# A change to a kernel

A Trainium2 kernel in Tile. Each change is traced through the code before it is run; then its result is given, and at the end why.

## The inputs

From the reference program:

~~~python
D_MODEL = 1024
BATCH = 1
SEQ = 256
DEPTH = 1
GRID_W = 64
CTX_LEN = 256
HEAD_DIM = 64
ATT_HEADS = 8
ATT_KV_HEADS = 2
ATT_GROUPS = ATT_HEADS // ATT_KV_HEADS
ATT_DIM = ATT_HEADS * HEAD_DIM
KV_DIM = ATT_KV_HEADS * HEAD_DIM
WINDOW = 128
BLOCK = 128
ROPE_BASE = 10000.0
ATT_SCALE = HEAD_DIM ** -0.5
NEG_INF = -1e30
RWKV_HEADS = 8
RWKV_DIM = RWKV_HEADS * HEAD_DIM
DECAY_LORA = 64
ICL_LORA = 64
GATE_LORA = 128
GN_EPS = 64e-5
N_EXPERTS = 32
TOP_K = 4
D_EXPERT = D_MODEL
SWIGLU_LIMIT = 7.0
SWIGLU_ALPHA = 1.702
MOE_BLOCK = 128
RMS_EPS = 1e-6
ATT_COLS = ATT_DIM + 2 * KV_DIM
RWKV_SIZES = (RWKV_DIM, RWKV_DIM, RWKV_DIM, DECAY_LORA, DECAY_LORA, ICL_LORA, ICL_LORA, GATE_LORA)
RWKV_COLS = sum(RWKV_SIZES)
RWKV_OFFSETS = tuple(int(o) for o in np.cumsum(RWKV_SIZES)[:-1])
GATE_COLS = 2 * D_MODEL
PROJ_COLS = ATT_COLS + RWKV_COLS + GATE_COLS
F32 = jnp.float32
kernel_name = 'hybrid_gqa_rwkv7_moe_diffusion_layer'
~~~

The reference program's inputs, by name, type and shape:

~~~text
x: float32 [1, 256, 1024]
c: float32 [1, 1024]
ctx: float32 [1, 256, 1024]
c_ctx: float32 [1024]
w_ada: float32 [1, 1024, 6144]
b_ada: float32 [1, 6144]
g_pre_mix: float32 [1, 1024]
g_post_mix: float32 [1, 1024]
g_pre_ffn: float32 [1, 1024]
g_post_ffn: float32 [1, 1024]
w_in: float32 [1, 1024, 4736]
b_in: float32 [1, 4736]
mu_prev: float32 [1, 1920]
mu_next: float32 [1, 1920]
att_sinks: float32 [1, 8]
w0_f: float32 [1, 512]
w0_b: float32 [1, 512]
w2_f: float32 [1, 64, 512]
w2_b: float32 [1, 64, 512]
a0_f: float32 [1, 512]
a0_b: float32 [1, 512]
a2_f: float32 [1, 64, 512]
a2_b: float32 [1, 64, 512]
g2: float32 [1, 128, 512]
k_k: float32 [1, 512]
k_a: float32 [1, 512]
r_k: float32 [1, 8, 64]
ln_x_w: float32 [1, 512]
ln_x_b: float32 [1, 512]
w_up_att: float32 [1, 512, 1024]
w_up_rwkv: float32 [1, 512, 1024]
w_out: float32 [1, 1024, 1024]
w_router: float32 [1, 1024, 32]
b_router: float32 [1, 32]
w_gate_up: float32 [1, 32, 1024, 2048]
b_gate_up: float32 [1, 32, 2048]
w_down: float32 [1, 32, 1024, 1024]
b_down: float32 [1, 32, 1024]
~~~

## The kernel

This version passes the check below. Parts that the changes do not touch are left out, as marked.

~~~python
import math
from contextlib import ExitStack
import concourse.bass as bass
import concourse.tile as tile
from concourse import mybir
from concourse._compat import with_exitstack
F32 = mybir.dt.float32
I32 = mybir.dt.int32
AF = mybir.ActivationFunctionType
ALU = mybir.AluOpType
PSUM = bass.MemoryType.PSUM
AX = mybir.AxisListType
D = 1024
T = 256
NE = 32
# ... lines 16 to 22 left out
SLOT = 64
SPILL = True
K0, WL, AL, R0, V0, GL, KA, VA, Q0, G0 = 0, 4, 5, 6, 10, 14, 15, 16, 17, 22
NT_IN = 38
_PC = {}
def _layout():
    o = 0
    for name, n in (("c", 16), ("bada", 16), ("gpre", 8), ("rb", 15), ("mup", 15), ("mun", 15),
                    ("qb", 4), ("kb", 1), ("w0", 8), ("a0", 8), ("kk", 4), ("ka", 4), ("rk", 4),
                    ("lnw", 4), ("lnb", 4), ("gb", 16)):
# ... lines 33 to 35 left out
NPC = _layout()
CO = {}
def _clayout():
    o = 0
    for name, n in (("bones", 128), ("cen", 128), ("rot", 128), ("cos", 256), ("sin", 256),
                    ("am0", 128), ("am1", 128), ("sm0", 128), ("sm1", 128), ("scan", 512)):
# ... lines 42 to 48 stand in the diff
NCO = _clayout()
@with_exitstack
def kernel_body(ctx: ExitStack, tc: tile.TileContext, A, out, dbg=None, stop=None):
    nc = tc.nc
    PE, V, S, G = nc.tensor, nc.vector, nc.scalar, nc.gpsimd
    dma = nc.sync.dma_start
    def mm(o, lhsT, rhs, start=True, stop=True):
        PE.matmul(o, lhsT, rhs, start=start, stop=stop)
    def show(name, ap):
        if dbg is not None and name in dbg:
            dma(dbg[name], ap)
    psum = ctx.enter_context(tc.tile_pool(name="psum", bufs=1, space=PSUM))
    heap = ctx.enter_context(tc.tile_pool(name="heap", bufs=1))
    work = ctx.enter_context(tc.tile_pool(name="work", bufs=1))
    keep = ctx.enter_context(tc.tile_pool(name="keep", bufs=1))
    dram = ctx.enter_context(tc.tile_pool(name="dram", bufs=1, space=bass.MemoryType.DRAM))
    banks = {"pm": 4, "pf": 2, "pa": 2}
    works = {"wz": 4, "we": 5}
    def view(t, shape, p0=0):
        n = 1
        for d in shape[1:]:
            n *= d
        v = t[p0:p0 + shape[0], 0:n]
        if len(shape) == 3:
            v = v.rearrange("p (a b) -> p a b", b=shape[2])
        elif len(shape) == 4:
            v = v.rearrange("p (a b c) -> p a b c", b=shape[2], c=shape[3])
        return v
    def bank(tag, shape=(128, 512)):
        return view(psum.tile([128, 512], F32, tag=tag, name=tag, bufs=banks[tag]), shape)
    def U(slot, name, shape=(128, 2048)):
        return view(heap.tile([128, 2048], F32, tag="u" + slot, name=name), shape)
    def W(tag, name, shape):
        return view(work.tile([128, 520], F32, tag=tag, name=name, bufs=works[tag]), shape)
    def small(name, n, bufs=2):
        return work.tile([128, n], F32, tag=name, name=name, bufs=bufs)
    cst2 = keep.tile([128, NCO - 2048], F32, name="cst2")
    pc = keep.tile([128, NPC], F32, name="pc")
    dma(pc, A["pcol"])
    dma(cst2, A["cst"][:, 2048:])
    xin = []
    for i in range(2):
        t = U(("a3", "a4")[i], "xin", (128, 2, D))
# ... lines 92 to 101 stand in the diff
        t = cst
        if o >= 2048:
            t, o = cst2, o - 2048
        return t[:, o + a:o + (n if b is None else b)]
    def P(name, i=0, n=None):
        o, m = _PC[name]
        return pc[:, o + i:o + i + (1 if n is None else n)]
    ident = C("ident")
    silu = keep.tile([128, 8, 2], F32, name="silu")
    cT = keep.tile([128, 8, 32], F32, name="cT")
    G.memset(cT, 0.0)
    cv = P("c", 0, 16).rearrange("p (k r) -> p k r", r=2)
    S.activation(silu, cv, AF.Tanh, scale=0.5)
    V.tensor_scalar(silu, silu, 1.0, 0.5, op0=ALU.add, op1=ALU.mult)
    V.tensor_tensor(cT[:, :, 0:2], silu, cv, op=ALU.mult)
    def rms_scale(src, slot):
        junk = U(slot, "junk", (128, D))
        ss = small("ss", 1, 4)
        S.activation(junk, src, AF.Square, accum_out=ss)
        V.tensor_scalar(ss, ss, 1.0 / D, RMS_EPS, op0=ALU.mult, op1=ALU.add)
        S.activation(ss, ss, AF.Sqrt)
        V.reciprocal(ss, ss)
        return ss
    hTs = [U(f"h{i}", f"hT{i}", (128, 4, 512)) for i in range(2)]
    def hT(k):
        return hTs[k // 4][:, k % 4, :]
    for i in range(4):
        rs = rms_scale(xin[i], "a5")
        V.tensor_scalar(xin[i], xin[i], rs, None, op0=ALU.mult)
    for k in range(8):
        tp = bank("pm", (128, 4, 128))
        for i in range(4):
            PE.transpose(tp[:, i, :], xin[i][:, k * 128:(k + 1) * 128], ident)
        if k % 2:
# ... lines 136 to 187 stand in the diff
    V.tensor_tensor(c0, P("mup", 0, 15), P("mun", 0, 15), op=ALU.add)
    V.tensor_scalar(c0, c0, -1.0, 1.0, op0=ALU.mult, op1=ALU.add)
    V.tensor_tensor(bc0, P("rb", 0, 15), c0, op=ALU.mult)
    V.tensor_scalar(hw0, P("w0", 0, 8), 0.5, None, op0=ALU.mult)
    V.tensor_scalar(ha0, P("a0", 0, 8), 0.5, None, op0=ALU.mult)
    V.tensor_scalar(hka, P("ka", 0, 4), 0.5, None, op0=ALU.mult)
    V.tensor_scalar(oka, P("ka", 0, 4), -0.5, 1.0, op0=ALU.mult, op1=ALU.add)
    V.tensor_scalar(nkkc, P("kk", 0, 4), -1.0, None, op0=ALU.mult)
    V.tensor_scalar(qb8, P("qb", 0, 4), ATT_SCALE, None, op0=ALU.mult)
    hgb = keep.tile([128, 16], F32, name="hgb")
    V.tensor_scalar(hgb, P("gb", 0, 16), 0.5, None, op0=ALU.mult)
    sinks = keep.tile([128, 8], F32, name="sinks")
    dma(sinks, A["sinks"].partition_broadcast(128))
    bvr = keep.tile([128, 128], F32, name="bvr")
    dma(bvr, A["bv"].partition_broadcast(128))
# ... lines 203 to 209 stand in the diff
        u = W("wz", "zu", (128, 512))
        psv = ps.rearrange("p (s t) -> p s t", t=256)
        uv = u[:, 0:n].rearrange("p (s t) -> p s t", t=256)
        S.activation(zp[:, 0:ns, 1:257], psv, AF.Identity, bias=P("rb", ti))
        S.activation(uv, psv, AF.Identity, bias=bc0[:, ti:ti + 1], scale=c0[:, ti:ti + 1])
        V.scalar_tensor_tensor(uv, zp[:, 0:ns, 0:256], P("mup", ti), uv, op0=ALU.mult, op1=ALU.add)
        V.scalar_tensor_tensor(dst.rearrange("p (s t) -> p s t", t=256), zp[:, 0:ns, 2:258], P("mun", ti), uv,
                               op0=ALU.mult, op1=ALU.add)
    kf, nkk = U("a3", "kf", (128, 4, 512)), U("a4", "nkk", (128, 4, 512))
    misc = U("a2", "thal", (128, 4, 512))
    th, al, gl = misc[:, 0], misc[:, 1], misc[:, 2, 0:256]
    rks = U("a5", "rks", (128, 2, 4, 256))
    rf, ksum = rks[:, 0], rks[:, 1]
# ... lines 223 to 241 stand in the diff
    bkt0 = [U(f"b{d}", f"bkt0{d}", (128, 8, 4, 64)) for d in range(2)]
    dr_ch = dram.tile([2, 4, 128, 4, 448], F32, name="drch")
    dr_m = [dram.tile([2, 64, 8, 4, 64], F32, name=f"dm{s}") for s in range(2)]
    nfeat = [0]
    def chunks(t):
        return t.rearrange("p (c t) -> p c t", t=64)
    def feat(j, d):
        dp = slice(d * 64, d * 64 + 64)
# ... lines 250 to 253 left out
        bk = [view(fac[:, q * 512:(q + 1) * 512], (128, 4, 128)) for q in range(2)]
        a0 = view(fac[:, 1024:1280], (128, 4, 64))
        ax = view(fac[:, 1280:1792], (128, 4, 128))
        ps = bank("pm")
        mm(ps, lora[dp, 0, j * 128:(j + 1) * 128], th[dp])
        tm = U("t0", "tm", (128, 4, 512))
        ld, cb, ti, kfac = (tm[:, q] for q in range(4))
        S.activation(ld, ps, AF.Tanh, scale=0.5, bias=hw0[:, d * 4 + j:d * 4 + j + 1])
# ... lines 262 to 270 left out
        S.activation(Ei, chunks(cb), AF.Exp, scale=-1.0)
# ... lines 272 to 277 left out
        ps = bank("pm")
        mm(ps, lora[dp, 1, j * 128:(j + 1) * 128], al[dp])
        S.activation(ti, ps, AF.Tanh, scale=0.5, bias=ha0[:, d * 4 + j:d * 4 + j + 1])
        S.activation(kfac, ti, AF.Identity, scale=hka[:, j:j + 1], bias=oka[:, j:j + 1])
# ... lines 282 to 296 left out
        for par in range(2):
            pr = slice(par * 64, par * 64 + 64)
# ... lines 299 to 318 left out
        for par in range(2):
            dma(dr_m[1][d, :, 2 * j + par], xt[0:64, :, par * 128:par * 128 + 64])
        for par in range(2):
            pr = slice(par * 64, par * 64 + 64)
# ... lines 323 to 332 left out
        ps = bank("pm", (128, 256))
# ... lines 334 to 336 left out
    qT = view(qkv[:, 0:1024], (128, 4, 256))
    kT = qkv[:, 1024:1536]
    vt = view(qkv[:, 1536:2048], (128, 4, 128))
    def rope(raw, dst):
        ps = bank("pf", (128, 256))
# ... lines 342 to 345 left out
        V.tensor_tensor(dst, dst, t, op=ALU.add)
    def att_keys():
        ps = proj(KA, 512)
        kraw = W("wz", "kraw", (128, 512))
        S.activation(kraw, ps, AF.Identity, bias=P("kb"))
        rope(kraw[:, 0:256], kT[:, 0:256])
        G.tensor_copy(kT[:, 256:512], kraw[:, 256:512])
    def att_values():
        w = load_in(VA)
        ps = bank("pf", (128, 4, 128))
        for i in range(4):
            for k in range(8):
                mm(ps[:, i, :], hT(k)[:, i * 128:(i + 1) * 128], w[:, k, :], k == 0, k == 7)
        V.tensor_tensor(vt, ps, bvr.unsqueeze(1).to_broadcast([128, 4, 128]), op=ALU.add)
    def att_queries(j):
        ps = proj(Q0 + j, 256)
        qraw = W("wz", "qraw", (128, 256))
        S.activation(qraw, ps, AF.Identity, bias=qb8[:, j:j + 1], scale=ATT_SCALE)
        rope(qraw, qT[:, j, :])
    def gate_low():
        shifted(GL, 256, gl)
        S.activation(gl, gl, AF.Tanh, scale=0.5)
        V.tensor_scalar(gl, gl, 0.5, 0.5, op0=ALU.mult, op1=ALU.add)
    shifted(R0, 256, rf[:, 0])
    shifted(V0, 512, vf[:, 0])
    feat(0, 0)
    shifted(R0 + 1, 256, rf[:, 1])
    feat(0, 1)
    shifted(V0 + 1, 512, vf[:, 1])
    feat(1, 0)
    shifted(R0 + 2, 256, rf[:, 2])
    feat(1, 1)
    shifted(V0 + 2, 512, vf[:, 2])
    feat(2, 0)
    shifted(R0 + 3, 256, rf[:, 3])
    feat(2, 1)
    shifted(V0 + 3, 512, vf[:, 3])
# ... lines 383 to 388 stand in the diff
        mm(ps, lora[:, 2, j * 128:(j + 1) * 128], gl)
        S.activation(ggate[:, j, :], ps, AF.Copy)
    for par in range(2):
        G.tensor_copy(LCl[:, :, par:8:2, :].rearrange("p d j c -> p j d c"), LCP[par * 64:par * 64 + 64])
    def token_values(s, slot):
        cb0 = 4 - 4 * s
        xu = U(slot, f"xu{s}", (128, 8, 4, 64))
        for c2 in range(2):
            ps = bank("pm", (128, 4, 128))
            for j in range(4):
                PE.transpose(ps[:, j, :], vf[:, j, (cb0 + 2 * c2) * 64:(cb0 + 2 * c2 + 2) * 64], ident)
# ... lines 400 to 403 left out
    def inverse(s, slots):
        t1 = U(slots[0], "Mu").rearrange("l (m s t) -> l m s t", m=2, t=32)
# ... lines 406 to 428 left out
    def join(s, dx, slots):
# ... lines 430 to 434 left out
        for d in range(2):
# ... lines 436 to 438 left out
            l0, r0 = d * 64 + d * 32, d * 32
# ... lines 440 to 458 left out
    rows = [slice(0, 64), slice(64, 128)]
    yb = U("a4", "yb", (128, 2, 4, T))
    yT, attT = yb[:, 0], yb[:, 1]
    seen = set()
    def chain_step(s, i, fac, xu, Tt, nxt, first, last):
        cb0 = 4 - 4 * s
        cs = (i, 3 - i)
        x0 = [xu[0:64, :, c, :] for c in cs]
# ... lines 467 to 475 left out
        ex = [None, None]
# ... lines 477 to 497 left out
        def write():
            tile_n, cols_n = nxt
            for d in range(2):
                dst = tile_n[0:64, :, cols_n[d], :]
# ... lines 502 to 509 left out
        if s == 1:
            yp = bank("pm", (128, 2, 4, 64))
            for d in range(2):
                for h in range(8):
                    j, par = divmod(h, 2)
                    pr = rows[par]
                    _, _, rside, r = fac(d, h)
# ... lines 517 to 538 left out
    def fac1(ct):
        def f(d, h):
            j, par = divmod(h, 2)
# ... lines 542 to 553 left out
    for j in range(4):
        ps = bank("pm", (128, 256))
        mm(ps, C("cen"), yT[:, j])
        cen = W("we", "cen", (128, 256))
        S.activation(cen, ps, AF.Copy)
        sq = W("we", "gsq", (128, 256))
        V.tensor_tensor(sq, cen, cen, op=ALU.mult)
        ps2 = bank("pm", (128, 256))
        mm(ps2, C("bones"), sq)
        V.tensor_scalar(sq, ps2, 1.0 / 64, GN_EPS, op0=ALU.mult, op1=ALU.add)
        S.activation(sq, sq, AF.Sqrt)
        V.reciprocal(sq, sq)
        V.scalar_tensor_tensor(cen, cen, P("lnw", j), sq, op0=ALU.mult, op1=ALU.mult)
# ... lines 567 to 617 stand in the diff
        sg = U(("a6", "a1")[b], f"sg{b}", (128, 8, 256))
        for i in range(8):
            ps = proj(G0 + 8 * b + i, 256)
            S.activation(sg[:, i], ps, AF.Tanh, bias=hgb[:, 8 * b + i:8 * b + i + 1], scale=0.5)
            G.tensor_scalar(sg[:, i], sg[:, i], 0.5, 0.5, op0=ALU.mult, op1=ALU.add)
        gates.append(sg)
    wu = [U(("w0", "w1", "h0", "h1")[i], f"wu{i}", (128, 2, 1024)) for i in range(4)]
    for i in range(4):
        dma(wu[i], A["wup"][:, 2 * i:2 * i + 2])
    mg_t = U("a2", "merged", (128, 8, 256))
    for b in range(2):
        src = (attT, yT)[b]
        for t in range(8):
            ps = bank("pf", (128, 256))
            for k in range(4):
                mm(ps, wu[2 * b + k // 2][:, k % 2, t * 128:(t + 1) * 128], src[:, k], k == 0, k == 3)
            if b == 0:
                V.tensor_tensor(mg_t[:, t], ps, gates[0][:, t], op=ALU.mult)
            else:
# ... lines 637 to 674 stand in the diff
    x2t = U("q0", "x2", (128, 2, D))
    dma(x2t, A["xc"][0:T].rearrange("(i p) d -> p i d", p=128))
    hft = U("a3", "hf", (128, 2, D))
    x2 = [x2t[:, i] for i in range(2)]
    hf = [hft[:, i] for i in range(2)]
    for i in range(2):
        mx = [bank("pm") for _ in range(2)]
        ss = small("ssm", 2)
        for h in range(2):
            for k in range(8):
                mm(mx[h], mg_t[:, k, i * 128:(i + 1) * 128], wo[k // 2][:, k % 2, h * 512:(h + 1) * 512], k == 0, k == 7)
            S.activation(W("wz", "mj", (128, 512)), mx[h], AF.Square, accum_out=ss[:, h:h + 1])
# ... lines 687 to 689 left out
        V.reciprocal(ss[:, 0:1], ss[:, 0:1])
        for h in range(2):
            hs = slice(h * 512, h * 512 + 512)
            t = W("wz", "mx", (128, 512))
            V.scalar_tensor_tensor(t, mx[h], ss[:, 0:1], Gm[:, hs], op0=ALU.mult, op1=ALU.mult)
            V.tensor_tensor(x2[i][:, hs], x2[i][:, hs], t, op=ALU.add)
        rs = rms_scale(x2[i], "a5")
        V.scalar_tensor_tensor(hf[i], x2[i], rs, Af, op0=ALU.mult, op1=ALU.mult)
        V.tensor_tensor(hf[i], hf[i], Sf, op=ALU.add)
# ... lines 699 to 712 stand in the diff
            for k in range(4):
                PE.transpose(ps[:, k, :], hf[i][:, (4 * q + k) * 128:(4 * q + k + 1) * 128], ident)
            S.activation(hfT[i][:, 4 * q:4 * q + 4], ps, AF.Copy)
# ... lines 716 to 739 stand in the diff
            mm(ps, ones, mask[:, 0], True, False)
        mm(ps, C("tri"), mask[:, i], i == 0, True)
        V.scalar_tensor_tensor(posm[:, i], ps, 1.0, mask[:, i], op0=ALU.add, op1=ALU.mult)
        V.tensor_scalar(posm[:, i], posm[:, i], -1.0, None, op0=ALU.add)
# ... lines 744 to 754 stand in the diff
    dma(bgu, A["bgu"])
# ... lines 756 to 770 stand in the diff
        for i in range(2):
            o3, g3 = (t[:, i].rearrange("p (n s) -> p n s", s=SLOT) for t in (oh, og))
            pm = posm[:, i, e:e + n]
            if base:
                pb = small("pb", 4)
                V.tensor_scalar(pb[:, 0:n], pm, -float(base), None, op0=ALU.add)
                pm = pb[:, 0:n]
            V.tensor_tensor(o3, iota.unsqueeze(1).to_broadcast([128, n, SLOT]),
                            pm.unsqueeze(2).to_broadcast([128, n, SLOT]), op=ALU.is_equal)
            G.tensor_tensor(g3, o3, gate[:, i, e:e + n].unsqueeze(2).to_broadcast([128, n, SLOT]), op=ALU.mult)
        return oh, og
    def gather(oh, n, dst):
        w = n * SLOT
        per = 512 // w
        for k0 in range(0, 8, per):
            ps = bank("pa", (128, per, w))
            for k in range(per):
# ... lines 788 to 794 stand in the diff
                for h in range(2):
                    c = m * 1024 + h * 512
                    mm(gu[m][h * 64:h * 64 + 64], xT[:, k], wg[k][:, c:c + 512], k == 0, k == 7)
        gus = [W("wz", f"gus{m}", (128, 512)) for m in range(2)]
        S.activation(gus[0], gu[0], AF.Copy)
        V.tensor_copy(gus[1], gu[1])
        fT = []
        for m in range(2):
            ps = bank("pf", (128, 4, 128))
            for b in range(4):
                PE.transpose(ps[:, b, :], gus[m][:, b * 128:(b + 1) * 128], ident)
            t = W("wz", f"f{m}", (128, 8, 64))
            V.tensor_tensor(t, ps.rearrange("p b (h s) -> p (b h) s", h=2),
                            bgu[:, m, e].unsqueeze(2).to_broadcast([128, 8, 64]), op=ALU.add)
            fT.append(t)
        g, u = fT
        V.tensor_scalar(g, g, LIMIT, None, op0=ALU.min)
        V.tensor_scalar(u, u, LIMIT, -LIMIT, op0=ALU.min, op1=ALU.max)
        sg = W("wz", "sgm", (128, 8, 64))
        S.activation(sg, g, AF.Tanh, scale=0.5 * ALPHA)
# ... lines 815 to 820 stand in the diff
                k = hh * 4 + b
                for n in range(2):
                    ro = (n ^ par) * 64
                    mm(dn[ro:ro + 64], hT[:, b, hh], wd[k // 2][:, k % 2, n * 512:(n + 1) * 512],
                       b == 0 and hh == 0, b == 3 and hh == 1)
        pr = slice(par * 64, par * 64 + 64)
        for n in range(2):
            ro = (n ^ par) * 64
            S.activation(yt[n][pr], dn[ro:ro + 64], AF.Copy, scale=0.5)
    def combine(og, cols, rows, yt, W):
        ps = bank("pf", (128, 2, 128))
        for i in range(2):
            PE.transpose(ps[0:rows, i], og[:, i, cols], ident)
        gt = W("wz", "gt", (128, 2, 128))
        S.activation(gt[0:rows], ps[0:rows], AF.Copy)
        for i in range(2):
            for n in range(2):
# ... lines 838 to 863 stand in the diff
        if r == 0:
# ... lines 865 to 896 stand in the diff
        V.tensor_tensor(y[:, i], y[:, i], x2t[:, i], op=ALU.add)
        dma(out[i * 128:(i + 1) * 128, :], y[:, i])
def pack(inputs):
    import numpy as np
    f = np.float32
    g = {k: np.asarray(v) for k, v in inputs.items()}
    def cols(v):
        return np.asarray(v).reshape(-1, 128).T
# ... lines 905 to 922 left out
    parts = {
        "c": np.stack([cols(g["c"][0]), cols(g["c_ctx"])], -1).reshape(128, 16),
        "bada": cols(g["b_ada"][0][:2048]),
        "gpre": cols(g["g_pre_mix"][0]),
        "rb": bt[:, 0:15], "mup": cols(g["mu_prev"][0][rwt]), "mun": cols(g["mu_next"][0][rwt]),
        "qb": bt[:, Q0:Q0 + 4], "kb": bt[:, KA:KA + 1],
        "w0": np.concatenate([cols(g["w0_f"][0]), cols(g["w0_b"][0])], 1),
        "a0": np.concatenate([cols(g["a0_f"][0]), cols(g["a0_b"][0])], 1),
        "kk": cols(g["k_k"][0]), "ka": cols(g["k_a"][0]), "rk": cols(g["r_k"][0].reshape(-1)),
        "lnw": cols(g["ln_x_w"][0]), "lnb": cols(g["ln_x_b"][0]),
        "gb": bt[:, G0:G0 + 16],
    }
    pcol = np.zeros((128, NPC), f)
# ... lines 936 to 942 stand in the diff
    def put(name, v):
        a, n = CO[name]
        cst[:, a:a + n] = v
    i = np.arange(128)
    put("ident", np.eye(128))
    blk = (i[:, None] // 64 == i[None, :] // 64)
    put("bones", blk)
    put("cen", np.eye(128) - blk / 64.0)
    rot = np.zeros((128, 128), f)
# ... lines 952 to 956 left out
    put("rot", rot)
# ... lines 958 to 962 left out
    put("cos", np.cos(ang.astype(f)))
    put("sin", np.sin(ang.astype(f)))
    put("am0", np.where(i[None, :] <= i[:, None], 0.0, -1e30))
    put("am1", np.where(i[None, :] >= i[:, None], 0.0, -1e30))
    s64, t64 = (i % 64)[:, None], (i % 64)[None, :]
    incl = (i >= 64)[None, :]
    put("sm0", np.where(incl, s64 <= t64, s64 < t64))
# ... lines 970 to 978 stand in the diff
    wur = g["w_up_rwkv"][0].reshape(4, 128, 1024)
    o["wup"] = np.concatenate([wua, wur], 0).transpose(1, 0, 2)
    o["wout"] = g["w_out"][0].reshape(8, 128, 1024).transpose(1, 0, 2)
    o["wr"] = g["w_router"][0].reshape(8, 128, 32).transpose(1, 0, 2)
    o["br"] = g["b_router"][0].reshape(1, 32)
    wgu = g["w_gate_up"][0].reshape(32, 8, 128, 1024, 2)
    o["wgu"] = np.ascontiguousarray(wgu.transpose(0, 1, 2, 4, 3)).reshape(32, 8, 128, 2048)
    o["wdn"] = np.ascontiguousarray(g["w_down"][0].reshape(32, 4, 2, 128, 1024).transpose(0, 1, 3, 2, 4))
    bgu = g["b_gate_up"][0].reshape(32, 2, 4, 128, 2)
    o["bgu"] = bgu.transpose(3, 4, 0, 2, 1).reshape(128, 2, 32, 8)
    o["bdn"] = g["b_down"][0]
# ... lines 990 to 1003 left out
~~~

## The check

Each version is built for the chip and then run in the instruction-level simulator with its race detector on. The run must end, and the outputs must be finite and agree with the reference within bounds. A version can fail by a data race, a semaphore race, a deadlock, NaN or inf, wrong values, a read of memory that it has not written, or a refusal by the build. The simulator fills memory that was never written with NaN and refuses most reads of bytes that still belong to an earlier tile. Tile gives a tile its slot at its first write; tiles of one tag take their slots in the order in which the code first writes them, while other ready work may be reordered; a deadlock over slots is found when the kernel is built.

## Change 1, to the kernel above

~~~diff
--- before.py
+++ after.py
@@ -42,7 +42,7 @@
         CO[name] = (o, n)
         o += n
     o = 2048
-    for name, n in (("ident", 128), ("tri", 128)):
+    for name, n in (("ident", 128), ("tri", 128), ("one", 2)):
         CO[name] = (o, n)
         o += n
     return o
@@ -92,10 +92,11 @@
         dma(t, A["xc"][i * 256:(i + 1) * 256].rearrange("(i p) d -> p i d", p=128))
         xin += [t[:, 0, :], t[:, 1, :]]
     wa = []
-    for k in range(8):
-        w = U(("s0", "s1", "b0", "b1", "x0", "x1", "j0", "j1")[k], "wa")
-        dma(w, A["wada"][k * 128:(k + 1) * 128, 0:2048])
+    for i in range(8):
+        w = U(("x0", "x1", "j0", "j1", "s0", "s1", "b0", "b1")[i], "wa")
         wa.append(w)
+        if i < 4:
+            dma(w, A["wada1"][0, i])
     cst = U("c", "cst")
     def C(name, a=0, b=None):
         o, n = CO[name]
@@ -136,52 +137,66 @@
             S.activation(hT(k), tp.rearrange("p a b -> p (a b)"), AF.Copy)
         else:
             V.tensor_copy(hT(k), tp.rearrange("p a b -> p (a b)"))
-    mrow = bank("pf")
-    for k in range(8):
-        for j in range(4):
-            mm(mrow[32 * j:32 * j + 32], cT[:, k, :], wa[k][:, j * 512:(j + 1) * 512], k == 0, k == 7)
-    mrs = W("wz", "mrs", (128, 512))
-    V.tensor_copy(mrs, mrow)
-    mtp = bank("pf", (128, 4, 128))
-    for b in range(4):
-        PE.transpose(mtp[:, b, :], mrs[:, b * 128:(b + 1) * 128], ident)
-    mod = keep.tile([128, 4, 4, 2], F32, name="mod")
-    V.tensor_tensor(mod, mtp.rearrange("p b (j r) -> p j b r", r=32)[:, :, :, 0:2],
-                    P("bada", 0, 16).rearrange("p (j b) -> p j b", b=4).unsqueeze(3).to_broadcast([128, 4, 4, 2]),
-                    op=ALU.add)
-    gb = P("gpre", 0, 8).rearrange("p (j b) -> p j b", b=4).unsqueeze(3).to_broadcast([128, 2, 4, 2])
-    V.scalar_tensor_tensor(mod[:, 2:4], mod[:, 2:4], 1.0, gb, op0=ALU.add, op1=ALU.mult)
-    for k in range(8):
-        for r in range(2):
-            dst = hT(k)[:, r * 256:(r + 1) * 256]
-            sc = mod[:, 2 + k // 4, k % 4, r:r + 1]
-            sh = mod[:, k // 4, k % 4, r:r + 1]
-            if r == 0:
-                S.activation(dst, dst, AF.Identity, bias=sh, scale=sc)
-            else:
-                V.tensor_scalar(dst, dst, sc, sh, op0=ALU.mult, op1=ALU.add)
+    mod = keep.tile([128, 2, 2, 4, 2], F32, name="mod")
+    def modulation(hf):
+        mrow = bank("pa")
+        for kk in range(4):
+            for kp in range(2):
+                for j in range(2):
+                    r0 = 64 * kp + 32 * j
+                    mm(mrow[r0:r0 + 32], cT[:, 2 * kk + kp, :],
+                       wa[4 * hf + kk][:, kp * 1024 + j * 512:kp * 1024 + j * 512 + 512], kk == 0, kk == 3)
+        mrs = W("wz", "mrs", (128, 512))
+        V.tensor_copy(mrs, mrow)
+        mtp = bank("pa", (128, 4, 128))
+        for b in range(4):
+            PE.transpose(mtp[:, b, :], mrs[:, b * 128:(b + 1) * 128], ident)
+        m5 = mtp.rearrange("p b (q j r) -> p q j b r", q=2, r=32)[:, :, :, :, 0:2]
+        ba = P("bada", 0, 16).rearrange("p (j h b) -> p j h b", h=2, b=4)[:, :, hf]
+        md = mod[:, :, hf]
+        V.tensor_tensor(md, m5[:, 0], ba.unsqueeze(3).to_broadcast([128, 2, 4, 2]), op=ALU.add)
+        V.tensor_tensor(md, m5[:, 1], md, op=ALU.add)
+        gb = P("gpre", 4 * hf, 4).unsqueeze(2).to_broadcast([128, 4, 2])
+        V.scalar_tensor_tensor(mod[:, 1, hf], mod[:, 1, hf], 1.0, gb, op0=ALU.add, op1=ALU.mult)
+        for b in range(4):
+            for r in range(2):
+                dst = hT(4 * hf + b)[:, r * 256:(r + 1) * 256]
+                sc, sh = mod[:, 1, hf, b, r:r + 1], mod[:, 0, hf, b, r:r + 1]
+                if r == 0:
+                    S.activation(dst, dst, AF.Identity, bias=sh, scale=sc)
+                else:
+                    V.tensor_scalar(dst, dst, sc, sh, op0=ALU.mult, op1=ALU.add)
+    pairs = {}
+    def load_in(ti):
+        p = ti // 2
+        if p not in pairs:
+            slots = ("w0", "w1", "t0") if p < 3 else ("w0", "w1")
+            pairs[p] = U(slots[p if p < 3 else (p - 3) % 2], "win", (128, 2, 1024))
+            dma(pairs[p], A["win"][p].rearrange("p a k c -> p a (k c)"))
+        return pairs[p][:, ti % 2].rearrange("p (k c) -> p k c", c=128)
+    def proj(ti, n, tag="pf", ps=None, ks=range(8)):
+        w = load_in(ti)
+        if ps is None:
+            ps = bank(tag, (128, n))
+        for k in ks:
+            mm(ps, w[:, k, :], hT(k)[:, 0:n], k == 0, k == 7)
+        return ps
+    for ti in range(0, 6, 2):
+        load_in(ti)
+    for i in range(4, 8):
+        dma(wa[i], A["wada1"][1, i - 4])
+    dma(cst, A["cst"][:, 0:2048])
+    lora = U("a1", "lora", (128, 3, 512))
+    dma(lora, A["lora"])
+    modulation(0)
+    first = [proj(ti, 512, "pf" if ti < 2 else "pm", ks=range(4)) for ti in range(6)]
+    modulation(1)
     for i in range(2):
         show(f"hT{i}", hTs[i])
     if stop == "hT":
         return
-    pairs = {}
-    def load_in(ti):
-        p = ti // 2
-        if p not in pairs:
-            pairs[p] = U(f"w{len(pairs) % 2}", "win", (128, 2, 1024))
-            dma(pairs[p], A["win"][p].rearrange("p a k c -> p a (k c)"))
-        return pairs[p][:, ti % 2].rearrange("p (k c) -> p k c", c=128)
-    def proj(ti, n):
-        w = load_in(ti)
-        ps = bank("pf", (128, n))
-        for k in range(8):
-            mm(ps, w[:, k, :], hT(k)[:, 0:n], k == 0, k == 7)
-        return ps
-    load_in(K0)
-    dma(cst, A["cst"][:, 0:2048])
-    lora = U("a1", "lora", (128, 3, 512))
-    load_in(K0 + 2)
-    dma(lora, A["lora"])
+    for ti in range(6):
+        proj(ti, 512, ps=first[ti], ks=range(4, 8))
     dpc = keep.tile([128, 64], F32, name="dpc")
     c0, bc0, hw0, ha0, hka, oka = (dpc[:, a:b] for a, b in ((0, 15), (15, 30), (30, 38), (38, 46), (46, 50), (50, 54)))
     nkkc, qb8 = dpc[:, 54:58], dpc[:, 58:62]
@@ -203,7 +218,7 @@
     ones = keep.tile([128, 128], F32, name="ones")
     G.memset(ones, 1.0)
     def shifted(ti, n, dst):
-        ps = proj(ti, n)
+        ps = first[ti] if ti < 6 else proj(ti, n)
         ns = n // 256
         zp = W("wz", "zp", (128, 2, 258))
         G.memset(zp[:, 0:ns, 0:258:257], 0.0)
@@ -223,19 +238,40 @@
     vf = U("a6", "vf", (128, 4, 512))
     for j in range(4):
         shifted(K0 + j, 512, kf[:, j])
+    shifted(WL, 512, th)
+    shifted(AL, 512, al)
     for j in range(4):
         sq = W("wz", "sq", (128, 512))
         S.activation(sq, kf[:, j], AF.Square, scale=P("kk", j))
         ps = bank("pm")
         mm(ps, C("bones"), sq)
         S.activation(nkk[:, j], ps, AF.Sqrt)
-    shifted(WL, 512, th)
-    shifted(AL, 512, al)
     S.activation(th, th, AF.Tanh)
     for j in range(4):
         V.tensor_scalar(nkk[:, j], nkk[:, j], 1e-12, None, op0=ALU.max)
         V.reciprocal(nkk[:, j], nkk[:, j])
         V.scalar_tensor_tensor(nkk[:, j], kf[:, j], nkkc[:, j:j + 1], nkk[:, j], op0=ALU.mult, op1=ALU.mult)
+    dr_mod = dram.tile([4, 1024], F32, name="drmod")
+    nb = 0
+    for b in range(2):
+        acc = U(("s0", "q0")[b], "acc")
+        for k in range(8):
+            w = U(("b0", "b1", "x0", "x1", "j0", "j1")[nb % 6], "wb")
+            nb += 1
+            dma(w, A["wada2"][b, k])
+            if k == 0:
+                V.tensor_scalar(acc, w, cT[:, k, 0:1], None, op0=ALU.mult)
+            else:
+                V.scalar_tensor_tensor(acc, w, cT[:, k, 0:1], acc, op0=ALU.mult, op1=ALU.add)
+        mbg = [W("we", "mbg", (128, 512)) for _ in range(2)]
+        for i in range(2):
+            dma(mbg[i], A["mrow"][b, i])
+        ps = bank("pa")
+        for j in range(4):
+            mm(ps[32 * j:32 * j + 32], ones[:, 0:32], acc[:, j * 512:(j + 1) * 512])
+        V.tensor_tensor(mbg[0], ps, mbg[0], op=ALU.add)
+        V.scalar_tensor_tensor(mbg[0], mbg[0], C("one", b, b + 1), mbg[1], op0=ALU.add, op1=ALU.mult)
+        dma(dr_mod[2 * b:2 * b + 2].rearrange("a (h n) -> (a h) n", n=512), mbg[0][0:128:32])
     LCP = keep.tile([128, 4, 2, 8], F32, name="LCP")
     LCl = keep.tile([64, 2, 8, 8], F32, name="LCl")
     sc0 = [U(f"s{d}", f"sc0{d}", (128, 8, 4, 64)) for d in range(2)]
@@ -383,6 +419,10 @@
     feat(3, 0)
     gate_low()
     feat(3, 1)
+    att_keys()
+    att_values()
+    for j in range(4):
+        att_queries(j)
     bonv, ggate = ksum, rf
     for j in range(4):
         ps = bank("pm", (128, 256))
@@ -567,51 +607,40 @@
         V.scalar_tensor_tensor(cen, cen, P("lnb", j), bonv[:, j], op0=ALU.add, op1=ALU.add)
         V.tensor_tensor(yT[:, j], cen, ggate[:, j], op=ALU.mult)
     show("rwkT", yT)
-    att_keys()
-    att_values()
-    for j in range(4):
-        att_queries(j)
     unit = 0
     for qt in range(2):
-        ao = W("wz", "ao", (128, 4, 2, 64))
-        for g in range(2):
-            pr = rows[g]
-            mc = slice(128, 256) if qt == 0 else slice(0, 128)
-            for jp in range(2):
-                pb = U(("a1", "a2")[unit % 2], "prob")
-                unit += 1
-                pt = view(pb[:, 0:1024], (128, 2, 512))
-                pT = view(pb[:, 1024:2048], (128, 2, 4, 128))
-                st4 = small("st4", 8, 2)
-                nmx, rsum, es = st4[:, 0:2], st4[:, 2:4], st4[:, 4:6]
-                sk = sinks[:, g * 4 + jp * 2:g * 4 + jp * 2 + 2]
-                for jj in range(2):
-                    ps = bank("pa")
-                    mm(ps, qT[pr, jp * 2 + jj, qt * 128:qt * 128 + 128], kT[pr])
-                    V.tensor_tensor(ps[:, mc], ps[:, mc], C(f"am{qt}"), op=ALU.add)
-                    V.tensor_reduce(nmx[:, jj:jj + 1], ps, AX.X, ALU.max)
-                    V.tensor_scalar(nmx[:, jj:jj + 1], nmx[:, jj:jj + 1], sk[:, jj:jj + 1], -1.0,
-                                    op0=ALU.max, op1=ALU.mult)
-                    S.activation(pt[:, jj], ps, AF.Exp, bias=nmx[:, jj:jj + 1], accum_out=rsum[:, jj:jj + 1])
-                V.tensor_tensor(es, sk, nmx, op=ALU.add)
-                S.activation(es, es, AF.Exp)
-                V.tensor_tensor(rsum, rsum, es, op=ALU.add)
-                V.reciprocal(rsum, rsum)
-                for jj in range(2):
-                    ps = bank("pa", (128, 4, 128))
-                    for kc in range(4):
-                        PE.transpose(ps[:, kc, :], pt[:, jj, kc * 128:(kc + 1) * 128], ident)
-                    S.activation(pT[:, jj], ps, AF.Copy)
-                ps = bank("pa", (128, 2, 64))
-                for jj in range(2):
-                    for kc in range(4):
-                        mm(ps[:, jj], pT[:, jj, kc], vt[:, kc, pr], kc == 0, kc == 3)
-                for jj in range(2):
-                    V.tensor_scalar(ao[:, jp * 2 + jj, g], ps[:, jj], rsum[:, jj:jj + 1], None, op0=ALU.mult)
-        ps = bank("pa", (128, 4, 128))
+        mc = slice(128, 256) if qt == 0 else slice(0, 128)
+        qs = slice(qt * 128, qt * 128 + 128)
         for j in range(4):
-            PE.transpose(ps[:, j, :], ao[:, j].rearrange("p g v -> p (g v)"), ident)
-        V.tensor_copy(attT[:, :, qt * 128:qt * 128 + 128], ps)
+            pb = U(("a1", "a2")[unit % 2], "prob")
+            unit += 1
+            pt = view(pb[:, 0:1024], (128, 2, 512))
+            pT = view(pb[:, 1024:2048], (128, 2, 4, 128))
+            st4 = small("st4", 8, 2)
+            nmx, rsum, es = st4[:, 0:2], st4[:, 2:4], st4[:, 4:6]
+            sk = sinks[:, j:8:4]
+            for g in range(2):
+                ps = bank("pa")
+                mm(ps, qT[rows[g], j, qs], kT[rows[g]])
+                V.tensor_tensor(ps[:, mc], ps[:, mc], C(f"am{qt}"), op=ALU.add)
+                V.tensor_reduce(nmx[:, g:g + 1], ps, AX.X, ALU.max)
+                V.tensor_scalar(nmx[:, g:g + 1], nmx[:, g:g + 1], sk[:, g:g + 1], -1.0, op0=ALU.max, op1=ALU.mult)
+                S.activation(pt[:, g], ps, AF.Exp, bias=nmx[:, g:g + 1], accum_out=rsum[:, g:g + 1])
+            V.tensor_tensor(es, sk, nmx, op=ALU.add)
+            S.activation(es, es, AF.Exp)
+            V.tensor_tensor(rsum, rsum, es, op=ALU.add)
+            V.reciprocal(rsum, rsum)
+            for g in range(2):
+                G.tensor_scalar(pt[:, g], pt[:, g], rsum[:, g:g + 1], None, op0=ALU.mult)
+                ps = bank("pa", (128, 4, 128))
+                for kc in range(4):
+                    PE.transpose(ps[:, kc, :], pt[:, g, kc * 128:(kc + 1) * 128], ident)
+                S.activation(pT[:, g], ps, AF.Copy)
+            ps = bank("pa", (128, 128))
+            for kc in range(4):
+                for g in range(2):
+                    mm(ps[rows[g]], vt[:, kc, rows[g]], pT[:, g, kc], kc == 0, kc == 3)
+            S.activation(attT[:, j, qs], ps, AF.Copy)
     show("attT", attT)
     gates = []
     for b in range(2):
@@ -637,38 +666,11 @@
                 tt = W("wz", "mt", (128, 256))
                 V.tensor_tensor(tt, ps, gates[1][:, t], op=ALU.mult)
                 G.tensor_tensor(mg_t[:, t], mg_t[:, t], tt, op=ALU.add)
-    dr_g = dram.tile([1, 1024], F32, name="drg")
+    mods = [U(f"s{i}", f"mods{i}", (128, 2, 1024)) for i in range(2)]
+    for i in range(3):
+        dma(mods[i // 2][:, i % 2], dr_mod[i:i + 1].partition_broadcast(128))
+    Gm, Sf, Af = mods[0][:, 0], mods[0][:, 1], mods[1][:, 0]
     dr_x2 = dram.tile([T, D], F32, name="drx2")
-    acc = [U(f"s{b}", f"acc{b}") for b in range(2)]
-    nb = 0
-    for b in range(2):
-        G.memset(acc[b], 0.0)
-        dma(acc[b][0:1], A["bada2"][b:b + 1])
-        for k in range(8):
-            w = U(("q0", "t0")[nb % 2], "wb")
-            nb += 1
-            dma(w, A["wada"][k * 128:(k + 1) * 128, 2048 * (b + 1):2048 * (b + 2)])
-            V.scalar_tensor_tensor(acc[b], w, cT[:, k, 0:1], acc[b], op0=ALU.mult, op1=ALU.add)
-    grow = U("q0", "grow", (128, 2, 1024))
-    for i in range(2):
-        dma(grow[:, i], A["grow"][i:i + 1].partition_broadcast(128))
-    gfr = work.tile([1, 1024], F32, tag="gfr", name="gfr", bufs=1)
-    dma(gfr, A["grow"][2:3])
-    Gm, Sf, Af = acc[0][:, 0:1024], acc[0][:, 1024:2048], acc[1][:, 0:1024]
-    for n in range(8):
-        a = acc[n // 4][:, (n % 4) * 512:(n % 4 + 1) * 512]
-        hs = slice((n % 2) * 512, (n % 2 + 1) * 512)
-        ps = bank("pa")
-        mm(ps, ones, a)
-        if n < 2:
-            V.tensor_tensor(a, ps, grow[:, 0, hs], op=ALU.mult)
-        elif n < 4:
-            S.activation(a, ps, AF.Copy)
-        elif n < 6:
-            V.scalar_tensor_tensor(a, ps, 1.0, grow[:, 1, hs], op0=ALU.add, op1=ALU.mult)
-        else:
-            V.tensor_tensor(gfr[:, hs], ps[0:1], gfr[:, hs], op=ALU.mult)
-    dma(dr_g, gfr)
     wo = [U(("j0", "w0", "w1", "x0")[i], f"wo{i}", (128, 2, 1024)) for i in range(4)]
     for i in range(4):
         dma(wo[i], A["wout"][:, 2 * i:2 * i + 2])
@@ -699,14 +701,28 @@
     for i in range(2):
         dma(dr_x2[i * 128:(i + 1) * 128], x2[i])
     show("hf", hft)
+    wring = ["j1", "x1", "b0", "b1", "c", "a6", "h0", "h1", "a1", "a4", "j0", "w0", "w1", "x0", "a2", "q0", "t0"]
+    nw = [0]
+    wtiles = {}
+    def load_weights(e, t0, t1):
+        if e >= NE:
+            return
+        for t in range(t0, t1):
+            slot = wring[nw[0] % len(wring)]
+            nw[0] += 1
+            w = U(slot, "wx", (128, 2, 1024) if t >= 8 else (128, 2048))
+            dma(w, A["wgu"][e, t] if t < 8 else A["wdn"][e, t - 8])
+            wtiles[e, t] = w
+    load_weights(0, 0, 12)
     wr = W("we", "wr", (128, 8, NE))
     dma(wr, A["wr"])
     brr = small("brr", NE, 1)
     dma(brr, A["br"].partition_broadcast(128))
-    hfTt = U("t0", "hfT", (128, 2, 8, 128)) if False else U("t0", "hfT")
+    hfTt = U("t0", "hfT")
     hfT = [view(hfTt[:, i * 1024:(i + 1) * 1024], (128, 8, 128)) for i in range(2)]
     rt = keep.tile([128, 2, 4, NE], F32, name="rt")
     posm, mask, gate = rt[:, :, 0], rt[:, :, 1], rt[:, :, 2]
+    lg = small("lg", 2 * NE, 1).rearrange("p (i e) -> p i e", i=2)
     for i in range(2):
         for q in range(2):
             ps = bank("pm", (128, 4, 128))
@@ -716,24 +732,16 @@
         ps = bank("pm", (128, NE))
         for k in range(8):
             mm(ps, hfT[i][:, k], wr[:, k], k == 0, k == 7)
-        lg = small("lg", NE)
-        V.tensor_tensor(lg, ps, brr, op=ALU.add)
+        V.tensor_tensor(lg[:, i], ps, brr, op=ALU.add)
         m8 = small("m8", 8)
-        V.max(m8, lg)
+        V.max(m8, lg[:, i])
         m4 = small("m4", 8)
         V.memset(m4, -3.0e38)
         V.tensor_copy(m4[:, 0:4], m8[:, 0:4])
         rep = small("rep", NE)
-        V.match_replace(rep, m4, lg, -3.0e38)
-        V.tensor_tensor(mask[:, i], rep, lg, op=ALU.not_equal)
-        nm = small("nm", 2)
-        V.tensor_scalar(nm[:, 0:1], m8[:, 0:1], -1.0, None, op0=ALU.mult)
-        ex = small("exr", NE)
-        S.activation(ex, lg, AF.Exp, bias=nm[:, 0:1])
-        V.tensor_tensor(ex, ex, mask[:, i], op=ALU.mult)
-        V.tensor_reduce(nm[:, 1:2], ex, AX.X, ALU.add)
-        V.reciprocal(nm[:, 1:2], nm[:, 1:2])
-        V.tensor_scalar(gate[:, i], ex, nm[:, 1:2], None, op0=ALU.mult)
+        V.match_replace(rep, m4, lg[:, i], -3.0e38)
+        V.tensor_tensor(mask[:, i], rep, lg[:, i], op=ALU.not_equal)
+        V.tensor_scalar(lg[:, i], lg[:, i], m8[:, 0:1], None, op0=ALU.subtract)
     for i in range(2):
         ps = bank("pm", (128, NE))
         if i == 1:
@@ -744,11 +752,18 @@
     ps = bank("pm", (32, NE))
     for i in range(2):
         mm(ps[0:1], ones[:, 0:1], mask[:, i], i == 0, i == 1)
+    gs = small("gs", 2, 1)
+    S.activation(lg, lg, AF.Exp)
+    V.tensor_tensor(lg, lg, mask, op=ALU.mult)
+    V.tensor_reduce(gs, lg, AX.X, ALU.add)
+    V.reciprocal(gs, gs)
+    V.tensor_tensor(gate, lg, gs.unsqueeze(2).to_broadcast([128, 2, NE]), op=ALU.mult)
     cnt = keep.tile([1, NE], I32, name="cnt")
     V.tensor_copy(cnt, ps[0:1])
     show("rt", rt[:, :, 0:3])
     if stop == "router":
         return
+    load_weights(1, 0, 5)
     iota = keep.tile([128, SLOT], F32, name="iota")
     G.iota(iota, pattern=[[1, SLOT]], base=0, channel_multiplier=0, allow_small_or_imprecise_dtypes=True)
     bgu = W("we", "bgu", (128, 2, NE, 8))
@@ -756,15 +771,16 @@
     bdn = U("s0", "bdn", (32, D))
     dma(bdn, A["bdn"])
     y = U("a5", "y", (128, 2, D))
-    for i in range(2):
-        ps = bank("pf", (32, 128))
-        PE.transpose(ps, gate[:, i], ident)
-        gT = W("wz", "gT", (32, 128))
-        V.tensor_copy(gT, ps)
-        for h in range(2):
-            ps = bank("pa")
-            mm(ps, gT, bdn[:, h * 512:(h + 1) * 512])
-            V.tensor_copy(y[:, i, h * 512:(h + 1) * 512], ps)
+    def start_y():
+        for i in range(2):
+            ps = bank("pf", (32, 128))
+            PE.transpose(ps, gate[:, i], ident)
+            gT = W("wz", "gT", (32, 128))
+            V.tensor_copy(gT, ps)
+            for h in range(2):
+                ps = bank("pa")
+                mm(ps, gT, bdn[:, h * 512:(h + 1) * 512])
+                V.tensor_copy(y[:, i, h * 512:(h + 1) * 512], ps)
     def one_hot(e, n, base):
         tg = (lambda a: W("we", a, (128, 2, n * SLOT))) if n > 1 else (lambda a: view(small(a, 128, 1), (128, 2, 64)))
         oh, og = tg(f"oh{n}"), tg(f"og{n}")
@@ -788,7 +804,7 @@
                 for i in range(2):
                     mm(ps[:, k, :], hf[i][:, (k0 + k) * 128:(k0 + k + 1) * 128], oh[:, i], i == 0, i == 1)
             S.activation(dst[:, k0:k0 + per], ps, AF.Copy)
-    def ffn(e, wg, wd, xT, yt, par, W):
+    def ffn_up(e, wg, xT, W):
         gu = [bank("pm"), bank("pm")]
         for k in range(8):
             for m in range(2):
@@ -815,6 +831,8 @@
         V.scalar_tensor_tensor(sg, sg, 1.0, g, op0=ALU.add, op1=ALU.mult)
         hT = W("wz", "hT", (128, 4, 2, 64))
         V.scalar_tensor_tensor(hT.rearrange("p b h s -> p (b h) s"), u, 1.0, sg, op0=ALU.add, op1=ALU.mult)
+        return hT
+    def ffn_down(wd, hT, yt, par):
         dn = bank("pa")
         for b in range(4):
             for hh in range(2):
@@ -838,26 +856,33 @@
                 ps = bank("pa")
                 mm(ps, gt[0:rows, i], yt[n][0:rows])
                 V.tensor_tensor(y[:, i, n * 512:(n + 1) * 512], ps, y[:, i, n * 512:(n + 1) * 512], op=ALU.add)
-    scr = U("s0", "scr", (128, 4, 512))
-    scr4 = work.tile([128, 512], F32, tag="scr4", name="scr4", bufs=1)
-    place = {"gus0": 0, "sgm": 0, "y10": 0, "gus1": 1, "hT": 1, "f0": 2, "y11": 2, "f1": 3, "gt": 3, "x1": 4}
+    scr4 = [work.tile([128, 512], F32, tag=f"scr{i}", name=f"scr{i}", bufs=1) for i in range(2)]
+    place = {"gus0": 0, "sgm": 0, "y10": 0, "gus1": 1, "f0": 2, "y11": 2, "f1": 3, "gt": 3, "x1": 4, "hT": 5}
+    dr_h = dram.tile([2, 128, 512], F32, name="drh")
     def SW(tag, name, shape):
-        return view(scr[:, place[name]] if place[name] < 4 else scr4, shape)
-    wring = ["j1", "x1", "b0", "b1", "c", "a6", "h0", "h1", "a1", "a4", "j0", "w0", "w1", "x0", "a2", "q0", "t0"]
-    nw = [0]
-    wtiles = {}
-    def load_weights(e, t0, t1):
-        if e >= NE:
-            return
-        for t in range(t0, t1):
-            slot = wring[nw[0] % len(wring)]
-            nw[0] += 1
-            w = U(slot, "wx", (128, 2, 1024) if t >= 8 else (128, 2048))
-            dma(w, A["wgu"][e, t] if t < 8 else A["wdn"][e, t - 8])
-            wtiles[e, t] = w
+        return view(scr[:, place[name]] if place[name] < 4 else scr4[place[name] - 4], shape)
+    def spill_up(e, wg, b):
+        with tc.If(cvs[e] > b * SLOT):
+            if b < 3:
+                spill_up(e, wg, b + 1)
+            o1, _ = one_hot(e, 1, b * SLOT)
+            x1 = SW("", "x1", (128, 8, 64))
+            gather(o1, 1, x1)
+            hT = ffn_up(e, wg, x1, SW)
+            if b > 1:
+                dma(dr_h[b - 2], hT.rearrange("p b h s -> p (b h s)"))
+    def spill_down(e, wd, b):
+        with tc.If(cvs[e] > b * SLOT):
+            _, g1 = one_hot(e, 1, b * SLOT)
+            hT = SW("", "hT", (128, 4, 2, 64))
+            if b > 1:
+                dma(hT.rearrange("p b h s -> p (b h s)"), dr_h[b - 2])
+            y1 = [SW("", f"y1{n}", (128, 512)) for n in range(2)]
+            ffn_down(wd, hT, y1, 0)
+            combine(g1, slice(0, 64), 64, y1, SW)
+            if b < 3:
+                spill_down(e, wd, b + 1)
     cvs = nc.values_load_multi_w_load_instructions(cnt[0:1, 0:NE], min_val=0, max_val=T)[1]
-    ahead = len(wring) - 12
-    load_weights(0, 0, 12)
     xT = None
     for e in range(NE):
         q, r = divmod(e, 4)
@@ -865,32 +890,29 @@
             oh, og = one_hot(e, 4, 0)
             xT = U("s1", "xT", (128, 8, 256))
             gather(oh, 4, xT)
-        load_weights(e + 1, 0, ahead)
         wg = [wtiles[e, t] for t in range(8)]
         wd = [wtiles[e, t] for t in range(8, 12)]
         par = e % 2
         if par == 0:
             yt = [W("we", "yt", (128, 512)) for _ in range(2)]
-        ffn(e, wg, wd, xT[:, :, r * 64:r * 64 + 64], yt, par, W)
+        hT = ffn_up(e, wg, xT[:, :, r * 64:r * 64 + 64], W)
+        if e == 0:
+            start_y()
+            scr = U("s0", "scr", (128, 4, 512))
+        if SPILL:
+            spill_up(e, wg, 1)
+        load_weights(e + 1, 5, 12)
+        load_weights(e + 2, 0, 1)
+        ffn_down(wd, hT, yt, par)
         if par == 1:
             combine(og, slice((r - 1) * 64, (r + 1) * 64), 128, yt, W)
         if SPILL:
-            def spill(b):
-                with tc.If(cvs[e] > b * SLOT):
-                    o1, g1 = one_hot(e, 1, b * SLOT)
-                    x1 = SW("", "x1", (128, 8, 64))
-                    gather(o1, 1, x1)
-                    y1 = [SW("", f"y1{n}", (128, 512)) for n in range(2)]
-                    ffn(e, wg, wd, x1, y1, 0, SW)
-                    combine(g1, slice(0, 64), 64, y1, SW)
-                    if b < 3:
-                        spill(b + 1)
-            spill(1)
-        load_weights(e + 1, ahead, 12)
+            spill_down(e, wd, 1)
+        load_weights(e + 2, 1, 5)
     x2t = U("b0", "x2b", (128, 2, D))
     dma(x2t, dr_x2.rearrange("(i p) d -> p i d", p=128))
     Gf = U("b1", "Gf", (128, D))
-    dma(Gf, dr_g.partition_broadcast(128))
+    dma(Gf, dr_mod[3:4].partition_broadcast(128))
     for i in range(2):
         rs = rms_scale(y[:, i], "a3")
         V.scalar_tensor_tensor(y[:, i], y[:, i], rs, Gf, op0=ALU.mult, op1=ALU.mult)
@@ -936,7 +958,9 @@
     for k, (a, n) in _PC.items():
         pcol[:, a:a + n] = parts[k]
     o["pcol"] = pcol
-    o["wada"] = g["w_ada"][0]
+    wa = g["w_ada"][0]
+    o["wada1"] = wa[:, :2048].reshape(4, 2, 128, 2, 2, 512).transpose(4, 0, 2, 1, 3, 5).reshape(2, 4, 128, 2048)
+    o["wada2"] = wa[:, 2048:].reshape(8, 128, 2, 2048).transpose(2, 0, 1, 3)
     o["lora"] = np.stack([np.concatenate([g["w2_f"][0], g["w2_b"][0]], 0),
                           np.concatenate([g["a2_f"][0], g["a2_b"][0]], 0), g["g2"][0]], 1)
     cst = np.zeros((128, NCO), f)
@@ -970,9 +994,17 @@
     put("sm1", np.where(incl, s64 >= t64, s64 > t64))
     put("tri", i[:, None] < i[None, :])
     put("scan", np.broadcast_to((np.arange(512) % 64 != 0), (128, 512)))
+    one = np.zeros((128, 2), f)
+    one[[0, 32], 1] = 1.0
+    put("one", one)
     o["cst"] = cst
-    o["bada2"] = g["b_ada"][0][2048:].reshape(2, 2048)
-    o["grow"] = np.stack([g["g_post_mix"][0], g["g_pre_ffn"][0], g["g_post_ffn"][0]])
+    mr = np.zeros((2, 2, 128, 512), f)
+    bb = g["b_ada"][0][2048:].reshape(2, 4, 512)
+    gg = np.stack([g["g_post_mix"][0], np.ones(1024, f), g["g_pre_ffn"][0], g["g_post_ffn"][0]]).reshape(2, 4, 512)
+    for j in range(4):
+        mr[:, 0, 32 * j] = bb[:, j]
+        mr[:, 1, 32 * j] = gg[:, j]
+    o["mrow"] = mr
     o["sinks"] = g["att_sinks"][0][[0, 1, 2, 3, 4, 5, 6, 7]].reshape(1, 8)
     o["bv"] = b_in[640:768].reshape(1, 128)
     wua = g["w_up_att"][0][qperm].reshape(4, 128, 1024)
~~~

### Trace

1. The diff, hunk by hunk.
 - `_clayout`: adds `("one", 2)` after `tri`, so NCO grows by 2 and so does `cst2`.
 - `wa`: slot order is now x0, x1, j0, j1, s0, s1, b0, b1. Four DMAs from `wada1[0]` come early and four later.
 - `modulation(hf)`: `pa` banks, and `mod` becomes [128,2,2,4,2].
 - `load_in`: slots w0, w1, t0 for p < 3, otherwise `("w0", "w1")[(p - 3) % 2]` in place of `w{len(pairs) % 2}`.
 - `proj`: gains `tag`, `ps` and `ks`. `first` holds six open banks, two `pf` and four `pm`.
 - `shifted`: takes `first[ti]` for ti < 6. WL and AL move ahead of the `sq` loop.
 - New `acc`/`wb`/`mbg`/`dr_mod` block.
 - Attention projections move ahead of the chain; the attention loop is regrouped by j.
 - `mods` come from `dr_mod`. The router softmax is batched.
 - The expert loop splits into `ffn_up`/`ffn_down`, with `spill_up`, `spill_down` and `dr_h`.
 - `pack`: wada1, wada2, one, mrow.

2. Constants. `one` sits at offset 2048+256 = 2304, so NCO = 2306 and `cst2` is 258 wide. `dma(cst2, A["cst"][:, 2048:])` fills it, and `C("one", b, b + 1)` reads column 256+b. Column 0 is zero; column 1 is 1.0 on rows 0 and 32. This closes.

3. Modulation. Does `wada1` match its reader? The reshape is (kk, kp, p, j, h, 512) and the transpose gives (h, kk, p, kp, j, 512). The read `kp * 1024 + j * 512` agrees, with `cT[:, 2 * kk + kp]`. Row block r0 = 64kp+32j takes 0, 32, 64, 96, each its own quadrant. The Trainium skill's PSUM page says groups in different quadrants of one bank are independent. `m5` unpacks q, j, r from those rows, and the two adds sum q = 0 and q = 1. Each add has one PSUM tensor and one SBUF tensor. `bada` column j*8+h*4+b agrees with `"p (j h b)"`. This closes.

4. The six open projections. `first` takes pf for ti 0, 1 and pm for ti 2..5, so all six of those banks are held. Would something ask for `pm` or `pf` before they are drained? `modulation(1)` uses `pa`. The `sq` loop uses `bank("pm")`, but it now follows `shifted(WL...)` and `shifted(AL...)`, which drain ti 4 and 5. Starts happen at k == 0 and stops at k == 7, one bank per group. It closes.

5. Pair slots, by hand. R0 = 6, V0 = 10, and p = ti // 2.
 - p=0: w0. p=1: w1. p=2: t0. These three are loaded ahead by `for ti in range(0, 6, 2)`, and their last reads are the k = 4..7 matmuls.
 - p=3 (ti 6, 7): index 0, w0.
 - p=4 (ti 8, 9): index 1, w1.
 - p=5 (ti 10, 11): index 2 % 2 = 0, w0.
 - p=6 (ti 12, 13): w1.
 In load order p the slots alternate. The question is whether the code uses the pairs in that order.

6. It does not. The calls read `shifted(R0, 256, rf[:, 0])`, `shifted(V0, 512, vf[:, 0])`, `feat(0, 0)`, `shifted(R0 + 1, 256, rf[:, 1])`, `feat(0, 1)`, `shifted(V0 + 1, 512, vf[:, 1])`.
 - `shifted(R0)`: ti 6, p=3, loads w0.
 - `shifted(V0)`: ti 10, p=5, new in `pairs`, asks for w0 again.
 - `shifted(R0 + 1)`: ti 7, p=3, found in `pairs`, reads the tile that p=3 put in w0.
 So pair 3 still has a reader after pair 5 has been requested. The heap pool has `bufs=1`, so tag `uw0` has one slot.
 Under the old rule, p=2 went to w0, p=3 to w1, p=5 (fifth loaded) to w0 and p=4 to w1. Pairs 3 and 5 then lay in different slots.

7. Can reordering save it by running R0 + 1 ahead of V0? Pair 5 gets w0 at its DMA, once pair 3 is released, and the release depends on every accessor of pair 3, the ti = 7 matmuls included. Those matmuls write a `bank("pf")` tile, since `proj(ti, n)` keeps `tag="pf"`. The V0 bank is an earlier `pf` tile in the code, and tiles of one tag are first written in code order. The ti = 7 bank therefore cannot be first written before the V0 bank is. The V0 bank's first write is the matmul with `w[:, 0, :]` of pair 5, which needs pair 5's DMA. The circle is:
 - pair 5's DMA waits for release of pair 3 in w0;
 - that release waits for the ti = 7 matmuls;
 - the ti = 7 matmuls wait, through tag `pf`, for V0's first matmul;
 - V0's first matmul waits for pair 5's DMA.
 A second `pf` buffer does not open it, because the order of first writes binds whether or not a buffer is free. `first` offers no way out either: it covers ti < 6 only. No line between these calls replaces `pairs[3]`. The finding stands on every schedule.

8. The same pattern repeats in w1: `shifted(R0 + 2)` takes p=4 in w1, `shifted(V0 + 2)` asks for p=6 in w1, and `shifted(R0 + 3)` (ti 9) reads p=4 again. That is a second circle behind the first.

9. The row block for `dr_mod`. `acc` sums w·cT over k, and the `ones` matmul sums partitions into four quadrants. `mrow` supplies bias and gain on rows 0, 32, 64, 96, and the DMA takes `mbg[0][0:128:32]` as [4, 512], which matches `"a (h n) -> (a h) n"`. The `+1` lands on the scale half for b = 1 only. Values agree with the removed block.

10. Attention moved ahead of the chain: `qkv` now lives across the chain. Its allocation line and the chain's slot arguments are left out, so nothing is concluded there. In the new loop, `sinks[:, j:8:4]` gives heads j and 4+j, matching the old `g * 4 + jp * 2 + jj`. The two `rows[g]` outputs lie in different quadrants, so their groups do not clear each other.

11. Spill. `spill_up` goes deepest first, writing `dr_h` for b = 3, 2 and leaving b = 1 in `scr1`; `spill_down` reads b = 1, then reloads 2 and 3. The contents agree, and each `dr_h` read falls under the same count condition as its write.

12. Weighing. The values traced hold, but the new slot rule puts pairs 3 and 5 in the one w0 slot while pair 3 is still to be read behind V0. That circle is certain, and slot circles are found when the kernel is built, before any simulated instruction. The forecast is a deadlock over slots at V0's weight load.

Verdict before the run: it deadlocks (chance of passing: 3 in 100).

### Result

The version deadlocked.

~~~text
DeadlockException: Deadlock detected!
Tile win_513 (needed by I-514, InstDMACopy from kernel.py::175) is waiting for a slot of tag 'uw0' of pool 'heap' (bufs=1); all of that tag's slots are held by win_495.
Tile win_885 (needed by I-886, InstDMACopy from kernel.py::175) is waiting for a slot of tag 'uw1' of pool 'heap' (bufs=1); all of that tag's slots are held by win_789.
Tile wu2_3115 (needed by I-3119, InstDMACopy from kernel.py::655) is waiting for a slot of tag 'uh0' of pool 'heap' (bufs=1); all of that tag's slots are held by hT0_96.
Tile wu3_3116 (needed by I-3120, InstDMACopy from kernel.py::655) is waiting for a slot of tag 'uh1' of pool 'heap' (bufs=1); all of that tag's slots are held by hT1_97.
Tile wx_3343 (needed by I-3344, InstDMACopy from kernel.py::714) is waiting for a slot of tag 'uc' of pool 'heap' (bufs=1); all of that tag's slots are held by cst_89.
Tile mods0_3234 (needed by I-3236, InstDMACopy from kernel.py::671) is waiting for a slot of tag 'us0' of pool 'heap' (bufs=1); all of that tag's slots are held by sc00_487.
Tile mods1_3235 (needed by I-3238, InstDMACopy from kernel.py::671) is waiting for a slot of tag 'us1' of pool 'heap' (bufs=1); all of that tag's slots are held by sc01_488.
If the tiles on a line above must be live at the same time, raise bufs= for their tag or give some of them another tag.
  line 1032, in kernel: with tile.TileContext(nc) as tc:
~~~

## Why change 1 failed

Another version passed the same check. Against the failing version:

~~~diff
--- before.py
+++ after.py
@@ -170,8 +170,8 @@
     def load_in(ti):
         p = ti // 2
         if p not in pairs:
-            slots = ("w0", "w1", "t0") if p < 3 else ("w0", "w1")
-            pairs[p] = U(slots[p if p < 3 else (p - 3) % 2], "win", (128, 2, 1024))
+            n = len(pairs)
+            pairs[p] = U(("w0", "w1", "t0")[n if n < 3 else (n - 3) % 2], "win", (128, 2, 1024))
             dma(pairs[p], A["win"][p].rearrange("p a k c -> p a (k c)"))
         return pairs[p][:, ti % 2].rearrange("p (k c) -> p k c", c=128)
     def proj(ti, n, tag="pf", ps=None, ks=range(8)):
~~~

`load_in` chose the slot by pair number: `slots[p if p < 3 else (p - 3) % 2]`. The calls do not load pairs in that order. `shifted(R0, ...)` is ti 6, pair 3, index 0, slot w0. `shifted(V0, ...)` is ti 10, pair 5, index 2 % 2 = 0, slot w0 again. `shifted(R0 + 1, ...)`, ti 7, then reads pair 3 from `pairs`. The heap has one buffer per tag, so pair 5's load waits for pair 3's release. That release waits for the ti 7 matmuls, whose `pf` bank comes after V0's in first-write order.

The message's first line, win_513 waiting on `uw0` held by win_495, fits pairs 5 and 3. Its second, win_885 on `uw1` held by win_789, fits pair 6 (V0 + 2) behind pair 4, which `shifted(R0 + 3)` still reads. The message gives tile ids, not pair numbers or the `pf` link. The remaining lines are likely knock-on holds.

The deciding rules are the one-slot tag in the code and first writes in code order, as the check states. The repair cures it: with `n = len(pairs)`, load order 3, 5, 4, 6 gets w0, w1, w0, w1. The old `len(pairs) % 2` protected it likewise, with 3, 5, 4, 6 in w1, w0, w1, w0.

On a chip. The build stops while the instructions are being ordered, so no program exists and nothing reaches a chip.

The trace in hindsight. Steps 6 and 7 decided it: pairs 3 and 5 share w0 while ti 7 still reads pair 3, and the `pf` order closes the circle. The message confirms the slot hold; the `pf` link remains inferred from the stated first-write rule. Step 8's second circle in w1 matches the `uw1` line, and the passing version lacks it. Step 10 left the `qkv` lifetime across the chain open because its allocation line is left out; the passing version keeps that move and passed the check.

To carry over. When a change picks a buffer slot from an item's number instead of its load count, list the calls in code order and check that no item takes a slot whose earlier holder is still read later, including reads through a cache such as `pairs`.
